# A change to a kernel

A Trainium2 kernel in raw Bass. Each change is traced through the code before it is run; then its result is given, and at the end why.

## The inputs

From the reference program:

~~~python
D_MODEL = 1024
BATCH = 1
SEQ = 512
DEPTH = 2
CHUNK = 64
CONV_W = 4
BR_W = 512
N_BRANCH = 3
DN_HEADS = 4
DN_DK = 128
DN_DV = 128
LRU_W = BR_W
LRU_BLOCKS = 8
LRU_BLK = LRU_W // LRU_BLOCKS
LRU_C = 8.0
LA_HEADS = 8
LA_HD = 64
LA_PAST = 8
LA_BAND = (LA_PAST + 1) * CHUNK
REL_CLIP = 128
MEM_LEN = 256
XA_HEADS = 4
XA_HD = D_MODEL // XA_HEADS
D_FF = 2816
ALPHA = (2 * DEPTH) ** 0.25
BETA = (8 * DEPTH) ** -0.25
LN_EPS = 1e-5
NORM_EPS = 1e-6
NEG_INF = -1e30
SPLITS = (DN_HEADS * DN_DK, DN_HEADS * DN_DK, DN_HEADS * DN_DV, DN_HEADS * DN_DV,
          DN_HEADS, DN_HEADS, LRU_W, LRU_W, LA_HEADS * LA_HD, LA_HEADS * LA_HD,
          LA_HEADS * LA_HD, N_BRANCH * D_MODEL)
N_IN = sum(SPLITS)
kernel_name = "hybrid_deltanet_rglru_chunkattn_deepnorm"
~~~

The reference program's inputs, by name, type and shape:

~~~text
x: float32 [1, 512, 1024]
mem: float32 [1, 256, 1024]
ln_g: float32 [2, 4, 1024]
ln_b: float32 [2, 4, 1024]
ffn_w12: float32 [2, 2, 1024, 5632]
ffn_w3: float32 [2, 2, 2816, 1024]
mix_w_in: float32 [2, 1024, 7688]
dn_conv_w: float32 [2, 4, 1536]
dn_a_log: float32 [2, 4]
dn_dt_bias: float32 [2, 4]
dn_norm_w: float32 [2, 128]
lru_conv_w: float32 [2, 4, 512]
lru_conv_b: float32 [2, 512]
lru_gate_w: float32 [2, 2, 8, 64, 64]
lru_gate_b: float32 [2, 2, 512]
lru_lambda: float32 [2, 512]
la_rel_bias: float32 [2, 8, 257]
w_branch: float32 [2, 3, 512, 1024]
mix_w_out: float32 [2, 1024, 1024]
xa_wq: float32 [2, 1024, 1024]
xa_wkv: float32 [2, 1024, 2048]
xa_wo: float32 [2, 1024, 1024]
~~~

## The kernel

This version passes the check below. Parts that the changes do not touch are left out, as marked.

~~~python
from contextlib import ExitStack, contextmanager
import numpy as np
import concourse.bass as bass
from concourse import mybir
F32 = mybir.dt.float32
F32R = mybir.dt.float32r
ALU = mybir.AluOpType
ACT = mybir.ActivationFunctionType
AX = mybir.AxisListType
P = 128
DEPTH = 2
SEQ = 512
DM = 1024
KD = DM // P
FF = 2816
KF = FF // P
# ... lines 17 to 19 left out
HA = 8
HDA = 64
# ... lines 22 to 25 left out
CH = SEQ // P
REL = 128
ALPHA = (2 * DEPTH) ** 0.25
LN_EPS = 1e-5
# ... lines 30 to 36 stand in the diff
PHASES = [("ffn_up0", 2 * KF, 2 * KF), ("ffn_down0", KD, 3 * KD), ("att_qk", 2 * KB, 2 * KB),
          ("att_v", CH, CH), ("lru_x", KB, KB), ("lru_g", KB, KB), ("mixer", 16 * HN, 13 * HN), ("mix_out", KD, KD), ("mem_k", KD, KD), ("x_qa", 4, 4),
          ("mem_v", 4, KD), ("x_qb", 4, 4), ("x_out", KD, KD), ("ffn_up1", 2 * KF, 2 * KF), ("ffn_down1", KD, 3 * KD)]
TILE0, UNIT0 = {}, {}
# ... lines 41 to 44 left out
TILES, UNITS = _t, _u
def mixer_tiles():
    tiles, unit = [], 0
    def add(kind, a, b, at=0, ends=True):
        nonlocal unit
        tiles.append((kind, a, b, unit, at))
        unit += ends
# ... lines 52 to 97 left out
    at = DN_PE.index((h, step))
    return min(FILL_END, 4 * PARTS[0] + FILL_LRU + sum(parts_before(*x) for x in DN_PE[:at + 1]))
def parts_before(h, step):
    return FILL_AHEAD.get((h, step), FILL.get(step, 0) if (h, step) in CORE else 0)
OWNER = {"ffn_up0": "d", "ffn_down0": "d", "att_qk": "a", "att_v": "a", "lru_x": "a", "lru_g": "a", "mixer": "both",
         "mix_out": "d", "mem_k": "a", "x_qa": "a", "mem_v": "a", "x_qb": "a", "x_out": "d",
         "ffn_up1": "d", "ffn_down1": "d"}
FREE_D, FREE_A = {}, {}
_d = _a = 0
for _name, _tiles, _units in PHASES:
    FREE_D[_name], FREE_A[_name] = _d, _a
    _d += {"d": _tiles, "a": 0, "both": MIXER_D[-1]}[OWNER[_name]]
    _a += {"a": _tiles, "d": 0, "both": MIXER_A[-1]}[OWNER[_name]]
FREED_D, FREED_A = _d, _a
P_LNG, P_LNB = 0, 4 * KD
# ... lines 113 to 120 left out
PAR = P_DT + 1
# ... lines 122 to 126 left out
X_VALUES_OUT = 2
X_QUERY_OUT = {4: 0, 5: 1, 7: 2, 9: 3}
X_OUT_AHEAD = {11: [(0, 0)], 12: [(1, 0)], 13: [(0, 1)], 14: [(1, 1)], 15: [(0, 2), (1, 2)]}
# ... lines 130 to 147 stand in the diff
        return ins.then_inc(self.sem, 1)
class Chain:
    def __init__(self, eng, handle):
        self.eng, self.sem, self.base, self.n = eng, handle, 0, 0
    def link(self, ins):
        self.n += 1
        ins.then_inc(self.sem, 1)
        self.eng.wait_ge(self.sem, self.base + self.n)
# ... lines 156 to 163 left out
def delta_steps(ahead, beside, core, tail, end):
    steps = [x for s in range(LEVELS) for x in beside(s, 0, -1)] + ahead(0)
# ... lines 166 to 175 left out
    steps = only(h, "v_turned", "kq", "inv0_turned")
# ... lines 177 to 195 left out
    steps = only(h, "t0", "c1", "qk", "q_dec")
# ... lines 197 to 221 left out
def trunk(nc, xT, memT, stream, par_d, ba_w_d, gate_w_d, table_d, const_d, ext_d, outT):
    with ExitStack() as ctx:
        def sem(name):
            return ctx.enter_context(nc.semaphore(name))
        def sb(name, shape, dt=F32, scope=ctx):
            return scope.enter_context(nc.sbuf_tensor(name, shape, dt))
        xf = sb("xf", [P, KD, SEQ])
        xh = sb("xh", [P, KD, SEQ], F32R)
        xl = sb("xl", [P, KD, SEQ], F32R)
        raw = sb("raw", [P, SLOTS, UNIT])
        wh = sb("wh", [P, SLOTS, UNIT], F32R)
        wl = sb("wl", [P, SLOTS, UNIT], F32R)
        const = sb("const", [P, CONST])
        par = sb("par", [P, PAR])
        sb("par_fill", [P, 40])
        tmp = [sb(f"tmp{n}", [P, SEQ]) for n in range(4)]
        y_sum = sb("y_sum", [P, SEQ])
        sq_sum = sb("sq_sum", [P, SEQ])
        ones = sb("ones", [P, P])
        mean_w = sb("mean_w", [P, P])
        eps_rms = sb("eps_rms", [P, 1])
        eps_l2 = sb("eps_l2", [P, 1])
        eps_0 = sb("eps_0", [P, 1])
        stat = sb("stat", [P, 5, CH])
        rooted = sb("rooted", [P, 1])
        rms_w = sb("rms_w", [P, 1])
        with ExitStack() as ffn:
            hh = sb("hh", [P, KF, SEQ], F32R, ffn)
            hl = sb("hl", [P, KF, SEQ], F32R, ffn)
# ... lines 251 to 266 left out
                bias = sb("bias", [P, HA, 2 * P], F32, att)
# ... lines 268 to 297 left out
        with ExitStack() as xa:
# ... lines 299 to 303 left out
            oh = sb("oh", [P, KD, SEQ], F32R, xa)
            ol = sb("ol", [P, KD, SEQ], F32R, xa)
# ... lines 306 to 313 left out
        ident = const[:, C_ID:C_ID + P]
# ... lines 315 to 320 left out
        const_loaded, par_loaded = sem("const_loaded"), sem("par_loaded")
        mix_par_loaded = [sem(f"mix_par_loaded{n}") for n in range(3)]
        ext_stored, bias_loaded, mem_loaded, out_stored = sem("ext_stored"), sem("bias_loaded"), sem("mem_loaded"), sem("out_stored")
        unit_loaded = [sem(f"unit_loaded{s}") for s in range(SLOTS)]
        hi_step, unit_split, unit_begun = sem("hi_step"), sem("unit_split"), sem("unit_begun")
        consts_set, waited_apart = sem("consts_set"), sem("waited_apart")
        acc_ready = Signal(sem("acc_ready"), TILES)
        freed_d = Signal(sem("freed_d"), FREED_D, start=4)
        freed_a = Signal(sem("freed_a"), FREED_A, start=4)
# ... lines 330 to 342 stand in the diff
        scores = Signal(sem("scores"), HA * CH)
        biased, row_max = Signal(sem("biased"), HA * CH), Signal(sem("row_max"), HA * CH)
        exps, probs = Signal(sem("exps"), HA * CH), Signal(sem("probs"), HA * CH)
        turned, turned_out = Signal(sem("turned"), HA * CH), Signal(sem("turned_out"), HA * CH)
        att_out = Signal(sem("att_out"), HA, start=1)
        yc_hi, yc_lo = Signal(sem("yc_hi"), KB), Signal(sem("yc_lo"), KB)
        lru_act, lru_dve = StepSignal(sem("lru_act"), LRU_ACT), StepSignal(sem("lru_dve"), LRU_DVE)
        lru_gates = Signal(sem("lru_gates"), 2 * KB)
        lam_arg, lam_exp, lam_ready = (Signal(sem(n), 1) for n in ("lam_arg", "lam_exp", "lam_ready"))
# ... lines 352 to 354 left out
        dn_pe, dn_act, dn_dve = (StepSignal(sem(n), steps) for n, steps in (("dn_pe", DN_PE), ("dn_act", DN_ACT), ("dn_dve", DN_DVE)))
        partial = Signal(sem("partial"), KD)
        merged, merged_hi, merged_lo = (Signal(sem(n), KD) for n in ("merged", "merged_hi", "merged_lo"))
        mem_hi, mem_lo = Signal(sem("mem_hi"), 1), Signal(sem("mem_lo"), 1)
        x_scores, x_row_max, x_exps, x_probs, x_turned, x_turned_out = (
            Signal(sem(n), HX * CH) for n in ("x_scores", "x_row_max", "x_exps", "x_probs", "x_turned", "x_turned_out"))
        x_att_out = Signal(sem("x_att_out"), 2 * HX, start=1)
        xo_hi, xo_lo = (Signal(sem(n), 2 * HX) for n in ("xo_hi", "xo_lo"))
        dve_step, act_step = sem("dve_step"), sem("act_step")
        acc = ctx.enter_context(nc.psum_tensor("acc", [P, 4, SEQ], F32))
        aux = ctx.enter_context(nc.psum_tensor("aux", [P, 4, SEQ], F32))
        B4, B5, B6, B7 = (aux[:, n, :] for n in range(4))
        def x_sc(n):
            return tmp[(n % 4) // 2][:, (n % 2) * MEM:(n % 2 + 1) * MEM]
        def tiles(bank):
            bank = bank[:, :]
            return bank.rearrange("p (c m) -> p c m", c=CH)
# ... lines 372 to 374 left out
        ROUNDS = DEPTH * UNITS // SLOTS
        block = ctx.enter_context(nc.Block())
        @block.sync
        def _(sp):
            x_rows = xT.rearrange("(k p) t -> p k t", p=P)
            for s in range(SLOTS):
                sp.dma_start(raw[:, s, :], stream[s]).then_inc(unit_loaded[s], 16)
                if s < 2:
                    half = slice(s * KD // 2, (s + 1) * KD // 2)
                    sp.dma_start(xf[:, half, :], x_rows[:, half, :]).then_inc(x_loaded[s], 16)
            with sp.Fori(1, ROUNDS) as i:
                for s in range(SLOTS):
                    sp.wait_ge(unit_split, i * SLOTS + (s - SLOTS + 1))
# ... lines 388 to 394 stand in the diff
        def _(pool):
            pool.dma_start(const[:, :], const_d).then_inc(const_loaded, 16)
            pool.memset(ones[:, :], 1.0).then_inc(consts_set, 1)
            pool.memset(mean_w[:, :], 1.0 / DM).then_inc(consts_set, 1)
            pool.memset(eps_rms[:, :], NORM_EPS).then_inc(consts_set, 1)
            pool.memset(eps_l2[:, :], 4 * NORM_EPS).then_inc(consts_set, 1)
            pool.memset(eps_0[:, :], 0.0).then_inc(consts_set, 1)
            pool.memset(rms_w[:, :], 4.0 / P).then_inc(consts_set, 1)
            def split(i, s):
                pool.tensor_scalar(wh[:, s, :], raw[:, s, :], 1.0, 0.0, ALU.mult, ALU.add).then_inc(hi_step, 1)
                pool.wait_ge(hi_step, i * SLOTS + (s + 1))
                pool.tensor_tensor(wl[:, s, :], raw[:, s, :], wh[:, s, :].bitcast(F32), ALU.subtract).then_inc(unit_split, 1)
# ... lines 407 to 415 left out
        def _(pe):
            def mm(out, w, x, start=True, stop=True):
                return pe.matmul(out, w, x, start=start, stop=stop, skip_group_check=True)
            def three(out, w_hi, w_lo, x_hi_, x_lo_, start, stop, begins=False, low_ready=None):
                first = mm(out, w_hi, x_hi_, start, False)
                if begins:
                    first.then_inc(unit_begun, 1)
                mm(out, w_lo, x_hi_, False, False)
                if low_ready is not None:
                    low_ready()
                return mm(out, w_hi, x_lo_, False, stop)
            def unit_here(layer, u):
                pe.wait_ge(unit_split, layer * UNITS + (u + 1))
            def unit(out, s, k_tiles, at, rhs, start, stop, ready=None, begins=True):
                for n, k in enumerate(k_tiles):
                    low_ready = None if ready is None else ready(k)
                    c = slice((at + n) * P, (at + n + 1) * P)
                    last = three(out, wh[:, s, c], wl[:, s, c], *rhs(k), start and n == 0,
                                 stop and n == len(k_tiles) - 1, begins=begins and n == 0, low_ready=low_ready)
                return last
            def of_x(k):
                return xh[:, k, :], xl[:, k, :]
            def halves_ready(l, hi, lo, at):
                def ready(k):
                    pe.wait_ge(hi.sem, hi.at(l, at + k + 1))
                    return lambda: pe.wait_ge(lo.sem, lo.at(l, at + k + 1))
                return ready
            def free_bank(l, name, t):
                sig, base = (freed_d, FREE_D[name]) if OWNER[name] == "d" else (freed_a, FREE_A[name])
                pe.wait_ge(sig.sem, sig.at(l, base) + t)
            def simple_tile(l, name, n, ready=None, cols=slice(0, SEQ), rhs=of_x, i=0):
# ... lines 447 to 455 stand in the diff
                    for n in range(4):
                        mm(acc[:, n, :], wh[:, n, k * P:(k + 1) * P], xl[:, k, :], False, False)
                low_ready = {}
                for k in range(together):
                    low_ready[k] = ready(k)
                    c = slice(k * P, (k + 1) * P)
                    for n in range(4):
                        if k == 0:
                            unit_here(l, UNIT0[name] + n)
                        first = mm(acc[:, n, :], wh[:, n, c], xh[:, k, :], k == 0, False)
                        if k == 0 and n == 0:
                            first.then_inc(unit_begun, 1)
                        mm(acc[:, n, :], wl[:, n, c], xh[:, k, :], False, False)
                    if k:
                        low_row(k - 1)
                low_row(together - 1)
                for n in range(4):
                    unit(acc[:, n, :], n, range(together, KD), together, of_x, False, True,
# ... lines 474 to 480 stand in the diff
                groups.append([(3, k) for k in range(together)])
                low_ready, low_waited = {}, set()
                for at, group in enumerate(groups + [[]]):
                    for n, k in group:
                        if n == 0:
                            low_ready[k] = ready(k)
# ... lines 487 to 489 left out
                        first = mm(acc[:, n, :], wh[:, n, c], xh[:, k, :], k == 0, False)
# ... lines 491 to 498 left out
                for n in range(4):
                    unit(acc[:, n, :], n, range(together, KD), together, of_x, False, True,
                         ready if n == 0 else None, begins=n > 0).then_inc(acc_ready.sem, 1)
            def out_projection(l, name, norm, tile, beside=None):
                with pe.Fori(0, KD // 4) as i:
                    for n in range(4):
                        free_bank(l, name, i * 4 + (n - 3))
# ... lines 506 to 529 stand in the diff
                    return unit(acc[:, n, :], n, range(KD), 0, rhs, True, True, ready if n == 0 else None)
# ... lines 531 to 537 stand in the diff
                inner_ready = halves_ready(l, inner_hi, inner_lo, which * KF)
                def tile(i, n):
# ... lines 540 to 551 stand in the diff
                for t in range(CH):
                    free_bank(l, "att_v", t - 3)
                for n in range(4):
                    unit_here(l, UNIT0["att_v"] + n)
                    for t in range(CH):
                        for m in range(2):
# ... lines 558 to 560 left out
                            first = mm(o, xh[:, k, tok], wh[:, n, c], k == 0, False)
# ... lines 562 to 888 left out
            def cross_attention(l):
# ... lines 890 to 920 left out
                for n in range(HX * CH):
# ... lines 922 to 929 left out
                        values(n // CH)
                    for tile, head in X_OUT_AHEAD.get(n, ()):
# ... lines 932 to 938 stand in the diff
                        free_bank(l, "x_out", n - 3)
# ... lines 940 to 946 stand in the diff
            pe.wait_ge(const_loaded, 16)
            with pe.Fori(0, DEPTH) as l:
# ... lines 949 to 961 left out
        HALF_STEP = 0.5 * 0.5 / ALPHA
# ... lines 963 to 965 left out
        def _(act):
            chain = Chain(act, act_step)
            def fn(out, in_, func, **kw):
                return act.activation(out, in_, func, **kw)
            def tile_ready(l, name, n):
                act.wait_ge(acc_ready.sem, acc_ready.at(l, TILE0[name] + 1) + n)
            def ffn_inner(l, which):
                up = f"ffn_up{which}"
                with act.Fori(0, KF // 2) as i:
                    for m in range(2):
                        tile_ready(l, up, i * 4 + 2 * m)
                        act.wait_ge(freed_d.sem, freed_d.at(l, FREE_D[up] + 2 * m) + i * 4)
                        fn(tmp[0][:, :], acc[:, 2 * m, :], ACT.Tanh, scale=0.5).then_inc(silu_th.sem, 1)
# ... lines 979 to 1003 stand in the diff
                for n in range(2 * KB):
                    tile_ready(l, "att_qk", n)
                    dst, scale = (aq[:, n, :], HDA ** -0.5) if n < KB else (ak[:, n - KB, :], 1.0)
                    fn(dst, acc[:, n % 4, :], ACT.Copy, scale=scale).then_inc(freed_a.sem, 1)
# ... lines 1008 to 1195 left out
                def split(d):
                    act.wait_ge(merged.sem, merged.at(l, d + 1))
                    fn(mh[:, d, :], xf[:, d, :], ACT.Copy).then_inc(merged_hi.sem, 1)
# ... lines 1199 to 1251 left out
            def mixer_loads(l):
# ... lines 1253 to 1255 left out
            act.sem_inc(freed_a.sem, 4)
            for k in range(KD):
# ... lines 1258 to 1268 stand in the diff
                act.dma_start(bias[:, :, :], bass.AP(tensor=ext_d.tensor, offset=0,
                                                     ap=[[1, P], [3 * P - 1, HA], [1, 2 * P]])).then_inc(bias_loaded, 16)
# ... lines 1271 to 1274 left out
                merge(l)
                memory_split(l)
# ... lines 1277 to 1284 stand in the diff
        @block.vector
        def _(dve):
            chain = Chain(dve, dve_step)
            link = chain.link
            tt_, ts_, stt_ = dve.tensor_tensor, dve.tensor_scalar, dve.scalar_tensor_tensor
            def tile_ready(l, name, n):
                dve.wait_ge(acc_ready.sem, acc_ready.at(l, TILE0[name] + 1) + n)
            def low(dst, whole, high):
                return tt_(dst, whole, high.bitcast(F32), ALU.subtract)
            def ffn_inner(l, which):
                up = f"ffn_up{which}"
                with dve.Fori(0, KF // 2) as i:
                    for m in range(2):
                        j = i * 2 + m
                        dve.wait_ge(silu_th.sem, silu_th.at(l, which * KF + 1) + j)
                        stt_(tmp[1][:, :], tmp[0][:, :], 1.0, acc[:, 2 * m, :], ALU.add, ALU.mult).then_inc(freed_d.sem, 1)
                        dve.wait_ge(freed_d.sem, freed_d.at(l, FREE_D[up] + 2 * m + 1) + i * 4)
                        tile_ready(l, up, i * 4 + (2 * m + 1))
                        tt_(tmp[2][:, :], tmp[1][:, :], acc[:, 2 * m + 1, :], ALU.mult).then_inc(freed_d.sem, 1)
# ... lines 1304 to 1350 stand in the diff
                link(tt_(t, e, t, ALU.mult))
                link(tt_(u, t, t, ALU.mult))
                link(ts_(e, u, 1.0 / 15, None, ALU.mult))
                for k in range(6, 0, -1):
                    link(stt_(e, e, 1.0 / (2 * k + 1), u, ALU.add, ALU.mult))
# ... lines 1356 to 1626 left out
                            done(dve.tensor_copy(state[:, :], B7[:, 0:P]), h, "s0")
# ... lines 1628 to 1668 left out
            dve.sem_inc(freed_d.sem, 4)
            dve.wait_ge(consts_set, 6)
            dve.wait_ge(const_loaded, 16)
            for k in range(KD):
                dve.wait_ge(x_hi.sem, k + 1)
# ... lines 1674 to 1681 stand in the diff
                delta(l)
                merge(l)
                dve.wait_ge(mem_hi.sem, mem_hi.at(l, 1))
                low(mel[:, :, :], mraw[:, :, :], meh[:, :, :]).then_inc(mem_lo.sem, 1)
# ... lines 1686 to 1693 stand in the diff
def pack(x, mem, ln_g, ln_b, ffn_w12, ffn_w3, mix_w_in, dn_conv_w, dn_a_log, dn_dt_bias, dn_norm_w, lru_conv_w,
         lru_conv_b, lru_gate_w, lru_gate_b, lru_lambda, la_rel_bias, w_branch, mix_w_out, xa_wq, xa_wkv, xa_wo):
    A = np.asarray
# ... lines 1697 to 1712 left out
    stream, par, ba, gw = [], [], [], []
# ... lines 1714 to 1726 left out
        for kind, a, b, _, at in MIXER:
# ... lines 1728 to 1766 left out
def kernel(**inputs):
# ... lines 1768 to 1771 left out
    ins = {n: nc.dram_tensor(n, a.shape, mybir.dt.from_np(a.dtype), kind="ExternalInput").ap() for n, a in arrays.items()}
# ... lines 1773 to 1778 left out
~~~

## The check

Each version is built for the chip and then run in the instruction-level simulator with its race detector on. The run must end, and the outputs must be finite and agree with the reference within bounds. A version can fail by a data race, a semaphore race, a deadlock, NaN or inf, wrong values, a read of memory that it has not written, or a refusal by the build. The simulator fills memory that was never written with NaN and refuses most reads of bytes that still belong to an earlier tile.

## Change 1, to the kernel above

~~~diff
--- before.py
+++ after.py
@@ -30,7 +30,7 @@
 NORM_EPS = 1e-6
 NEG = -1e30
 LRU_C = 8.0
-LAYER_LINKS = 189
+LAYER_LINKS = 211
 UNIT = 1024
 SLOTS = 4
 LEVELS = 7
@@ -130,18 +130,44 @@
 X_AHEAD = 2
 C_ID, C_CAUSAL, C_FLIP, C_LEVEL = 0, P, 2 * P, 3 * P
 CONST = (3 + LEVELS) * P
+HALF = SEQ // 2
+SPLIT = {0: (KD - 1,), 1: (), 2: (KD - 3, KD - 2, KD - 1), 3: ()}
+def halves_of(norm):
+    return (0, 1) if SPLIT[norm] else (None,)
+def tokens(half):
+    return slice(0, SEQ) if half is None else slice(half * HALF, (half + 1) * HALF)
+def chunks(half):
+    return range(CH) if half is None else range(half * CH // 2, (half + 1) * CH // 2)
+def tile_steps(norm):
+    whole = [(norm, d, None) for d in range(KD) if d not in SPLIT[norm]]
+    return whole + [(norm, d, half) for half in halves_of(norm) for d in SPLIT[norm]]
+def tile_before(norm, d, half):
+    return norm, d - 1, half if d - 1 in SPLIT[norm] else None
+LN_TILES = [x for norm in range(4) for x in tile_steps(norm)]
+LN_ADDS = [x for x in LN_TILES if x[1]]
+LN_SQ_ADDS = [x for x in LN_ADDS if x[1] < KD - 1]
+LN_AHEAD = [x for x in LN_TILES if x[2] == 0]
+LN_STATS = [(norm, half) for norm in range(4) for half in halves_of(norm)]
+LN_RATES = [(norm, half, x) for norm, half in LN_STATS for x in range(2)]
+LN_ROWS = [(norm, half, d) for norm, half in LN_STATS for d in range(KD)]
+LN_ORDER = {
+    0: ["s0", "r0", 0, 1, 2, "t7", 3, "s1", 4, "r1", 5, 6, 7],
+    2: ["s0", "r0", 0, "t5", 1, "t6", 2, 3, "t7", 4, "s1", 5, "r1", 6, 7]}
+SUMS_AT, SPREAD_AT = 5, 13
 class Signal:
     def __init__(self, handle, per_layer, start=0):
         self.sem, self.per_layer, self.start = handle, per_layer, start
     def at(self, layer, n):
         return layer * self.per_layer + (self.start + n)
 class StepSignal:
-    def __init__(self, handle, steps):
-        self.sem, self.steps, self.next = handle, steps, 0
+    def __init__(self, handle, steps, start=0):
+        self.sem, self.steps, self.next, self.start = handle, steps, 0, start
         self.place = {step: n for n, step in enumerate(steps)}
         assert len(self.place) == len(steps)
-    def after(self, layer, *step):
-        return layer * len(self.steps) + (self.place[step] + 1)
+    def after(self, layer, *step, back=0):
+        return layer * len(self.steps) + (self.start + self.place[step] + 1 - back * len(self.steps))
+    def before(self, layer):
+        return layer * len(self.steps) + self.start
     def done(self, ins, *step):
         assert self.steps[self.next % len(self.steps)] == step, (step, self.steps[self.next % len(self.steps)])
         self.next += 1
@@ -330,13 +356,15 @@
         silu_th = Signal(sem("silu_th"), 2 * KF)
         inner_hi = Signal(sem("inner_hi"), 2 * KF)
         inner_lo = Signal(sem("inner_lo"), 2 * KF)
-        y_sq = Signal(sem("y_sq"), 4 * KD)
-        y_added, sq_added = (Signal(sem(n), 4 * n_) for n, n_ in (("y_added", KD - 1), ("sq_added", KD - 2)))
-        means_ready, sums_ready, x_whole = Signal(sem("means_ready"), 4), Signal(sem("sums_ready"), 4), Signal(sem("x_whole"), KD)
-        variance, deviation = Signal(sem("variance"), 4), Signal(sem("deviation"), 4)
-        rate_ready, rate_spread = Signal(sem("rate_ready"), 8), Signal(sem("rate_spread"), 8)
-        centred, affine = Signal(sem("centred"), 4 * KD), Signal(sem("affine"), 4 * KD)
-        x_hi, x_lo = Signal(sem("x_hi"), 4 * KD, KD), Signal(sem("x_lo"), 4 * KD, KD)
+        y_sq, y_added = StepSignal(sem("y_sq"), LN_TILES), StepSignal(sem("y_added"), LN_ADDS)
+        sq_added = StepSignal(sem("sq_added"), LN_SQ_ADDS)
+        ahead_ready, ahead_evicted = (StepSignal(sem(n), LN_AHEAD) for n in ("ahead_ready", "ahead_evicted"))
+        means_ready, sums_ready, variance, deviation = (
+            StepSignal(sem(n), LN_STATS) for n in ("means_ready", "sums_ready", "variance", "deviation"))
+        rate_ready, rate_spread = (StepSignal(sem(n), LN_RATES) for n in ("rate_ready", "rate_spread"))
+        x_whole = Signal(sem("x_whole"), KD)
+        centred, affine = (StepSignal(sem(n), LN_ROWS) for n in ("centred", "affine"))
+        x_hi, x_lo = (StepSignal(sem(n), LN_ROWS, start=KD) for n in ("x_hi", "x_lo"))
         ext_padded = Signal(sem("ext_padded"), 1)
         bias_flipped, bias_copied = Signal(sem("bias_flipped"), 4), Signal(sem("bias_copied"), 4)
         bias_masked = Signal(sem("bias_masked"), 1)
@@ -388,7 +416,7 @@
                     sp.dma_start(raw[:, s, :], stream[i * SLOTS + s]).then_inc(unit_loaded[s], 16)
             out_rows = outT.rearrange("(k p) t -> p k t", p=P)
             for d in range(KD):
-                sp.wait_ge(affine.sem, affine.at(DEPTH - 1, 3 * KD + d + 1))
+                sp.wait_ge(affine.sem, affine.after(DEPTH - 1, 3, None, d))
                 sp.dma_start(out_rows[:, d, :], xf[:, d, :]).then_inc(out_stored, 16)
             sp.wait_ge(out_stored, KD * 16)
         @block.gpsimd
@@ -447,9 +475,102 @@
                 free_bank(l, name, i * 4 + (n - 3))
                 unit_here(l, i * 4 + (UNIT0[name] + n))
                 unit(acc[:, n % 4, cols], n % SLOTS, range(KD), 0, rhs, True, True, ready).then_inc(acc_ready.sem, 1)
+            def normed(l, norm, half=None):
+                back = 1 if norm < 0 else 0
+                def ready(k):
+                    step = norm % 4, half, k
+                    pe.wait_ge(x_hi.sem, x_hi.after(l, *step, back=back))
+                    return lambda: pe.wait_ge(x_lo.sem, x_lo.after(l, *step, back=back))
+                return ready
+            def x_half(half):
+                return lambda k: (xh[:, k, tokens(half)], xl[:, k, tokens(half)])
+            def first_pairs(l, name, half, ready, groups, behind, slots=True):
+                low_ready, low_waited = {}, set()
+                for at, group in enumerate(groups + [[]]):
+                    for n, k in group:
+                        if n == 0:
+                            low_ready[k] = ready(k)
+                        if k == 0 and half != 1:
+                            unit_here(l, UNIT0[name] + n)
+                        c = slice(k * P, (k + 1) * P)
+                        first = mm(acc[:, n, tokens(half)], wh[:, n, c], xh[:, k, tokens(half)], k == 0, False)
+                        if k == 0 and n == 0 and half != 1:
+                            first.then_inc(unit_begun, 1)
+                        mm(acc[:, n, tokens(half)], wl[:, n, c], xh[:, k, tokens(half)], False, False)
+                    for n, k in groups[at - 1] if at else []:
+                        if k not in low_waited:
+                            low_waited.add(k)
+                            low_ready[k]()
+                        mm(acc[:, n, tokens(half)], wh[:, n, k * P:(k + 1) * P], xl[:, k, tokens(half)], False, k == KD - 1)
+                    if at in behind:
+                        behind[at](l)
+            def first_rows(l, name, half, ready, together):
+                for n in range(4):
+                    unit(acc[:, n, tokens(half)], n, range(together, KD), together, x_half(half), False, True,
+                         ready if n == 0 else None, begins=n > 0).then_inc(acc_ready.sem, 1)
+            def first_halves(l, name, norm):
+                free_bank(l, name, 0)
+                last_unit = 3
+                groups = [[(n, k) for n in range(3)] for k in range(last_unit)]
+                groups.append([(n, last_unit) for n in range(3)] + [(3, k) for k in range(last_unit + 1)])
+                groups += [[(n, k) for n in range(4)] for k in range(last_unit + 1, KD)]
+                first_pairs(l, name, 0, normed(l, norm - 1, 0), groups,
+                            {1: lambda l: half_sums(l, norm - 1, 1), 5: lambda l: half_spread(l, norm - 1, 1)})
+                together = KD - 2
+                ready = normed(l, norm - 1, 1)
+                first_pairs(l, name, 1, ready, [[(n, k) for n in range(4)] for k in range(together)], {})
+                first_rows(l, name, 1, ready, together)
+            def half_sums(l, norm, half):
+                pe.wait_ge(sq_added.sem, sq_added.after(l, *tile_before(norm, KD - 1, half)))
+                for n, c in enumerate(chunks(half)):
+                    mm(aux[:, n, half:half + 1], sq_sum[:, c * P:(c + 1) * P], mean_w[:, 0:1], True, False)
+                pe.wait_ge(y_added.sem, y_added.after(l, norm, KD - 1, half))
+                for n, c in enumerate(chunks(half)):
+                    last = mm(aux[:, 2, HALF + n:HALF + n + 1], y_sum[:, c * P:(c + 1) * P], mean_w[:, 0:1])
+                means_ready.done(last, norm, half)
+                pe.wait_ge(y_sq.sem, y_sq.after(l, norm, KD - 1, half))
+                for n, c in enumerate(chunks(half)):
+                    last = mm(aux[:, n, half:half + 1], tmp[3][:, c * P:(c + 1) * P], mean_w[:, 0:1], False, True)
+                sums_ready.done(last, norm, half)
+            def half_spread(l, norm, half):
+                for x in range(2):
+                    pe.wait_ge(rate_ready.sem, rate_ready.after(l, norm, half, x))
+                    for c in chunks(half):
+                        last = mm(aux[:, 2 + x, c * P:(c + 1) * P], stat[:, 3 + x, c:c + 1].broadcast_to([P, P]), ident)
+                    rate_spread.done(last, norm, half, x)
+            def split_tiles(l, name, norm, pieces):
+                tiles_ = SPLIT[norm]
+                for half in range(2):
+                    steps = [(d, u, k, at, ready) for d in tiles_ for u, k, at, ready in pieces(d)]
+                    for n, (d, u, k, at, ready) in enumerate(steps):
+                        opens = n == 0 or steps[n - 1][0] != d
+                        new_unit = n == 0 or steps[n - 1][1] != u
+                        closes = n == len(steps) - 1 or steps[n + 1][0] != d
+                        if opens and half == 0:
+                            free_bank(l, name, d - 3)
+                        if new_unit and half == 0:
+                            unit_here(l, u)
+                        if ready is not None and half == 0:
+                            ready(k)()
+                        c = slice(at * P, (at + 1) * P)
+                        w, o = u % SLOTS, acc[:, d % 4, tokens(half)]
+                        hi, lo = (x[:, k, tokens(half)] for x in inner_of(name))
+                        last = three(o, wh[:, w, c], wl[:, w, c], hi, lo, opens, closes,
+                                     begins=new_unit and (half == 0) == (n == 0))
+                        if closes:
+                            if half == 0:
+                                ahead_ready.done(last, norm, d, 0)
+                            else:
+                                last.then_inc(acc_ready.sem, 1)
+                        if half == 1 and n == SUMS_AT:
+                            half_sums(l, norm, 0)
+                        if half == 1 and n == SPREAD_AT:
+                            half_spread(l, norm, 0)
+            def inner_of(name):
+                return (oh, ol) if name == "x_out" else (hh, hl)
             def first_four(l, name, norm):
                 free_bank(l, name, 0)
-                ready = halves_ready(l, x_hi, x_lo, (norm - 1) * KD)
+                ready = normed(l, norm - 1)
                 together = KD - 2
                 def low_row(k):
                     low_ready[k]()
@@ -474,7 +595,7 @@
                          ready if n == 0 else None, begins=n > 0).then_inc(acc_ready.sem, 1)
             def first_by_arrival(l, name, norm):
                 free_bank(l, name, 0)
-                ready = halves_ready(l, x_hi, x_lo, (norm - 1) * KD)
+                ready = normed(l, norm - 1)
                 together = KD - 2
                 early = [(n, k) for n in range(3) for k in range(together)]
                 groups = [[(n, k) for n, k in early if max(2 * n, k) == at] for at in range(together)]
@@ -506,24 +627,24 @@
                         tile(i, n).then_inc(acc_ready.sem, 1)
                 norm_sums(l, norm, beside)
             def norm_sums(l, norm, beside=None):
-                pe.wait_ge(sq_added.sem, sq_added.at(l, (norm + 1) * (KD - 2)))
+                pe.wait_ge(sq_added.sem, sq_added.after(l, norm, KD - 2, None))
                 for c in range(CH):
                     mm(aux[:, c, 0:1], sq_sum[:, c * P:(c + 1) * P], mean_w[:, 0:1], True, False)
-                pe.wait_ge(y_added.sem, y_added.at(l, (norm + 1) * (KD - 1)))
+                pe.wait_ge(y_added.sem, y_added.after(l, norm, KD - 1, None))
                 for c in range(CH):
                     last = mm(acc[:, 3, c:c + 1], y_sum[:, c * P:(c + 1) * P], mean_w[:, 0:1])
-                last.then_inc(means_ready.sem, 1)
-                pe.wait_ge(y_sq.sem, y_sq.at(l, (norm + 1) * KD))
+                means_ready.done(last, norm, None)
+                pe.wait_ge(y_sq.sem, y_sq.after(l, norm, KD - 1, None))
                 for c in range(CH):
                     last = mm(aux[:, c, 0:1], tmp[3][:, c * P:(c + 1) * P], mean_w[:, 0:1], False, True)
-                last.then_inc(sums_ready.sem, 1)
+                sums_ready.done(last, norm, None)
                 if beside is not None:
                     beside(l)
                 for n in range(2):
-                    pe.wait_ge(rate_ready.sem, rate_ready.at(l, 2 * norm + n + 1))
+                    pe.wait_ge(rate_ready.sem, rate_ready.after(l, norm, None, n))
                     for c in range(CH):
                         last = mm(aux[:, 2 + n, c * P:(c + 1) * P], stat[:, 3 + n, c:c + 1].broadcast_to([P, P]), ident)
-                    last.then_inc(rate_spread.sem, 1)
+                    rate_spread.done(last, norm, None, n)
             def one_unit(l, name, rhs, ready):
                 def tile(i, n):
                     unit_here(l, i * 4 + (UNIT0[name] + n))
@@ -531,7 +652,7 @@
                 return tile
             def ffn(l, which, norm):
                 up, down = f"ffn_up{which}", f"ffn_down{which}"
-                (first_four if which else first_by_arrival)(l, up, norm)
+                (first_halves if which else first_by_arrival)(l, up, norm)
                 with pe.Fori(1, KF // 2) as i:
                     for n in range(4):
                         simple_tile(l, up, n, i=i)
@@ -540,12 +661,20 @@
                     parts = [range(0, 8), range(8, 16), range(16, KF)]
                     for m, ks in enumerate(parts):
                         unit_here(l, i * 12 + (UNIT0[down] + 3 * n + m))
-                        last = unit(acc[:, n, :], (3 * n + m) % SLOTS, ks, 0, lambda k: (hh[:, k, :], hl[:, k, :]),
+                        last = unit(acc[:, n % 4, :], (3 * n + m) % SLOTS, ks, 0, lambda k: (hh[:, k, :], hl[:, k, :]),
                                     m == 0, m == 2, inner_ready if n == 0 else None)
                     return last
-                out_projection(l, down, norm, tile)
+                if not SPLIT[norm]:
+                    out_projection(l, down, norm, tile)
+                    return
+                for n in range(KD - 1):
+                    free_bank(l, down, n - 3)
+                    tile(0, n).then_inc(acc_ready.sem, 1)
+                def pieces(d):
+                    return [(UNIT0[down] + 3 * d + k // 8, k, k % 8, None) for k in range(KF)]
+                split_tiles(l, down, norm, pieces)
             def attention(l):
-                first_four(l, "att_qk", 1)
+                first_halves(l, "att_qk", 1)
                 ba_product(l)
                 for n in range(KB, 2 * KB):
                     simple_tile(l, "att_qk", n)
@@ -932,7 +1061,7 @@
                         out_ahead(l, tile, head)
             def x_out_projection(l):
                 done = 2 * (HX - 1)
-                for n in range(KD):
+                for n in range(KD - len(SPLIT[2])):
                     if n < X_AHEAD:
                         last = unit(acc[:, n, :], n, range(done, KD), done, of_o, False, True, o_ready(l), begins=n > 0)
                     else:
@@ -940,7 +1069,7 @@
                         unit_here(l, UNIT0["x_out"] + n)
                         last = unit(acc[:, n % 4, :], n % SLOTS, range(KD), 0, of_o, True, True)
                     last.then_inc(acc_ready.sem, 1)
-                norm_sums(l, 2)
+                split_tiles(l, "x_out", 2, lambda d: [(UNIT0["x_out"] + d, k, k, None) for k in range(KD)])
             pe.sem_inc(att_out.sem, 1)
             pe.sem_inc(x_att_out.sem, 1)
             pe.wait_ge(consts_set, 6)
@@ -979,25 +1108,47 @@
                         act.wait_ge(freed_d.sem, freed_d.at(l, FREE_D[up] + 2 * m + 2) + i * 4)
                         fn(hh[:, i * 2 + m, :], tmp[2][:, :], ACT.Copy).then_inc(inner_hi.sem, 1)
             def out_projection(l, name, norm):
-                for d in range(KD):
-                    act.wait_ge(freed_d.sem, freed_d.at(l, FREE_D[name] + 1 + d))
+                def square(d, half):
+                    if half == 0:
+                        act.wait_ge(ahead_evicted.sem, ahead_evicted.after(l, norm, d, 0))
+                    else:
+                        act.wait_ge(freed_d.sem, freed_d.at(l, FREE_D[name] + 1 + d))
                     if d >= 2:
-                        act.wait_ge(sq_added.sem, sq_added.at(l, norm * (KD - 2) + d - 1))
-                    fn(tmp[3][:, :] if d else sq_sum[:, :], xf[:, d, :], ACT.Square).then_inc(y_sq.sem, 1)
+                        act.wait_ge(sq_added.sem, sq_added.after(l, *tile_before(norm, d, half)))
+                    t = tokens(half)
+                    y_sq.done(fn((tmp[3] if d else sq_sum)[:, t], xf[:, d, t], ACT.Square), norm, d, half)
+                for _, d, half in tile_steps(norm):
+                    if half != 1:
+                        square(d, half)
                 fn(rooted[:, :], eps_l2[:, :], ACT.Sqrt, bias=eps_0[:, :])
-            def layer_norm(l, norm, beside=None, loads=None):
-                act.wait_ge(variance.sem, variance.at(l, norm + 1))
-                fn(stat[:, 2, :], stat[:, 2, :], ACT.Sqrt, bias=eps_0[:, :]).then_inc(deviation.sem, 1)
+                return square
+            def layer_norm(l, norm, beside=None, loads=None, square=None):
+                def root(half):
+                    cs = slice(chunks(half)[0], chunks(half)[-1] + 1)
+                    act.wait_ge(variance.sem, variance.after(l, norm, half))
+                    deviation.done(fn(stat[:, 2, cs], stat[:, 2, cs], ACT.Sqrt, bias=eps_0[:, :]), norm, half)
+                def row(d, half):
+                    t = tokens(half)
+                    act.wait_ge(centred.sem, centred.after(l, norm, half, d))
+                    c = norm * KD + d
+                    affine.done(fn(xf[:, d, t], xf[:, d, t], ACT.Identity, scale=par[:, P_LNG + c:P_LNG + c + 1],
+                                   bias=par[:, P_LNB + c:P_LNB + c + 1]), norm, half, d)
+                    act.wait_ge(affine.sem, affine.after(l, norm, half, d))
+                    x_hi.done(fn(xh[:, d, t], xf[:, d, t], ACT.Copy), norm, half, d)
+                root(halves_of(norm)[0])
                 if loads is not None:
                     loads(l)
                 act.wait_ge(par_loaded, l * 16 + 16)
+                if SPLIT[norm]:
+                    for step in LN_ORDER[norm][2:]:
+                        if step == "s1":
+                            root(1)
+                        elif isinstance(step, int):
+                            row(step, 0)
+                        elif step[0] == "t":
+                            square(int(step[1]), 1)
                 for d in range(KD):
-                    act.wait_ge(centred.sem, centred.at(l, norm * KD + d + 1))
-                    c = norm * KD + d
-                    fn(xf[:, d, :], xf[:, d, :], ACT.Identity, scale=par[:, P_LNG + c:P_LNG + c + 1],
-                       bias=par[:, P_LNB + c:P_LNB + c + 1]).then_inc(affine.sem, 1)
-                    act.wait_ge(affine.sem, affine.at(l, norm * KD + d + 1))
-                    fn(xh[:, d, :], xf[:, d, :], ACT.Copy).then_inc(x_hi.sem, 1)
+                    row(d, halves_of(norm)[-1])
                     if beside is not None:
                         beside(l, d)
             def attention(l):
@@ -1258,11 +1409,11 @@
                 act.wait_ge(x_loaded[2 * k // KD], 16)
                 fn(xh[:, k, :], xf[:, k, :], ACT.Copy).then_inc(x_hi.sem, 1)
             with act.Fori(0, DEPTH) as l:
-                act.wait_ge(x_hi.sem, x_hi.at(l, 0))
+                act.wait_ge(x_hi.sem, x_hi.before(l))
                 act.dma_start(par[:, :], par_d[l]).then_inc(par_loaded, 16)
                 ffn_inner(l, 0)
-                out_projection(l, "ffn_down0", 0)
-                layer_norm(l, 0, loads=mixer_loads)
+                square = out_projection(l, "ffn_down0", 0)
+                layer_norm(l, 0, loads=mixer_loads, square=square)
                 act.wait_ge(ext_padded.sem, ext_padded.at(l, 1))
                 act.dma_start(ext_d, ext[:, :]).then_inc(ext_stored, 16)
                 act.wait_ge(ext_stored, l * 16 + 16)
@@ -1277,8 +1428,8 @@
                 out_projection(l, "mix_out", 1)
                 layer_norm(l, 1, keys_out)
                 cross_attention(l)
-                out_projection(l, "x_out", 2)
-                layer_norm(l, 2)
+                square = out_projection(l, "x_out", 2)
+                layer_norm(l, 2, square=square)
                 ffn_inner(l, 1)
                 out_projection(l, "ffn_down1", 3)
                 layer_norm(l, 3)
@@ -1304,47 +1455,89 @@
                         dve.wait_ge(inner_hi.sem, inner_hi.at(l, which * KF + 1) + j)
                         low(hl[:, j, :], tmp[2][:, :], hh[:, j, :]).then_inc(inner_lo.sem, 1)
             def out_projection(l, name, norm, factor, parts=False):
-                for d in range(KD):
+                def tile(d, half):
+                    t = tokens(half)
                     if parts:
                         tt_(xf[:, d, :], xh[:, d, :].bitcast(F32), xl[:, d, :].bitcast(F32), ALU.add).then_inc(x_whole.sem, 1)
                         dve.wait_ge(x_whole.sem, x_whole.at(l, 1) + d)
-                    tile_ready(l, name, d)
-                    stt_(xf[:, d, :], acc[:, d % 4, :], factor, xf[:, d, :], ALU.mult, ALU.add).then_inc(freed_d.sem, 1)
+                    if half == 0:
+                        dve.wait_ge(ahead_ready.sem, ahead_ready.after(l, norm, d, 0))
+                    else:
+                        tile_ready(l, name, d)
+                    evicted = stt_(xf[:, d, t], acc[:, d % 4, t], factor, xf[:, d, t], ALU.mult, ALU.add)
+                    if half == 0:
+                        ahead_evicted.done(evicted, norm, d, 0)
+                    else:
+                        evicted.then_inc(freed_d.sem, 1)
                     if d == 0:
-                        continue
-                    dve.wait_ge(freed_d.sem, freed_d.at(l, FREE_D[name] + 1 + d))
+                        return
+                    if half == 0:
+                        dve.wait_ge(ahead_evicted.sem, ahead_evicted.after(l, norm, d, 0))
+                    else:
+                        dve.wait_ge(freed_d.sem, freed_d.at(l, FREE_D[name] + 1 + d))
+                    before = tile_before(norm, d, half)
                     if d >= 2:
-                        dve.wait_ge(y_added.sem, y_added.at(l, norm * (KD - 1) + d - 1))
-                    tt_(y_sum[:, :], xf[:, 0, :] if d == 1 else y_sum[:, :], xf[:, d, :], ALU.add).then_inc(y_added.sem, 1)
+                        dve.wait_ge(y_added.sem, y_added.after(l, *before))
+                    y_added.done(tt_(y_sum[:, t], xf[:, 0, t] if d == 1 else y_sum[:, t], xf[:, d, t], ALU.add), norm, d, half)
                     if d == KD - 1:
-                        continue
-                    dve.wait_ge(y_sq.sem, y_sq.at(l, norm * KD + d + 1))
+                        return
+                    dve.wait_ge(y_sq.sem, y_sq.after(l, norm, d, half))
                     if d >= 2:
-                        dve.wait_ge(sq_added.sem, sq_added.at(l, norm * (KD - 2) + d - 1))
-                    tt_(sq_sum[:, :], sq_sum[:, :], tmp[3][:, :], ALU.add).then_inc(sq_added.sem, 1)
-            def layer_norm(l, norm):
-                dve.wait_ge(means_ready.sem, means_ready.at(l, norm + 1))
-                dve.wait_ge(sums_ready.sem, sums_ready.at(l, norm + 1))
-                link(dve.tensor_copy(stat[:, 0, :], acc[:, 3, 0:CH]))
-                link(tt_(stat[:, 1, :], stat[:, 0, :], stat[:, 0, :], ALU.mult))
-                link(stt_(stat[:, 2, :], stat[:, 1, :], -1.0, aux[:, :, 0:1].rearrange("p c a -> p (c a)"), ALU.mult, ALU.add))
-                ts_(stat[:, 2, :], stat[:, 2, :], 0.0, LN_EPS / ALPHA ** 2, ALU.max, ALU.add).then_inc(variance.sem, 1)
-                dve.wait_ge(deviation.sem, deviation.at(l, norm + 1))
-                dve.reciprocal(stat[:, 3, :], stat[:, 2, :]).then_inc(rate_ready.sem, 1)
-                dve.wait_ge(rate_ready.sem, rate_ready.at(l, 2 * norm + 1))
-                tt_(stat[:, 4, :], stat[:, 0, :], stat[:, 3, :], ALU.mult).then_inc(rate_ready.sem, 1)
-                def split(d):
-                    dve.wait_ge(x_hi.sem, x_hi.at(l, norm * KD + d + 1))
-                    low(xl[:, d, :], xf[:, d, :], xh[:, d, :]).then_inc(x_lo.sem, 1)
-                dve.wait_ge(rate_spread.sem, rate_spread.at(l, 2 * norm + 1))
+                        dve.wait_ge(sq_added.sem, sq_added.after(l, *before))
+                    sq_added.done(tt_(sq_sum[:, t], sq_sum[:, t], tmp[3][:, t], ALU.add), norm, d, half)
+                for _, d, half in tile_steps(norm):
+                    if half != 1:
+                        tile(d, half)
+                return tile
+            def layer_norm(l, norm, tile=None):
+                def sums(half):
+                    cs = slice(chunks(half)[0], chunks(half)[-1] + 1)
+                    mean, sq = ((acc[:, 3, 0:CH], aux[:, :, 0:1]) if half is None else
+                                (aux[:, 2, HALF:HALF + CH // 2], aux[:, 0:CH // 2, half:half + 1]))
+                    dve.wait_ge(means_ready.sem, means_ready.after(l, norm, half))
+                    dve.wait_ge(sums_ready.sem, sums_ready.after(l, norm, half))
+                    link(dve.tensor_copy(stat[:, 0, cs], mean))
+                    link(tt_(stat[:, 1, cs], stat[:, 0, cs], stat[:, 0, cs], ALU.mult))
+                    link(stt_(stat[:, 2, cs], stat[:, 1, cs], -1.0, sq.rearrange("p c a -> p (c a)"), ALU.mult, ALU.add))
+                    variance.done(ts_(stat[:, 2, cs], stat[:, 2, cs], 0.0, LN_EPS / ALPHA ** 2, ALU.max, ALU.add), norm, half)
+                def rates_of(half):
+                    cs = slice(chunks(half)[0], chunks(half)[-1] + 1)
+                    dve.wait_ge(deviation.sem, deviation.after(l, norm, half))
+                    rate_ready.done(dve.reciprocal(stat[:, 3, cs], stat[:, 2, cs]), norm, half, 0)
+                    dve.wait_ge(rate_ready.sem, rate_ready.after(l, norm, half, 0))
+                    rate_ready.done(tt_(stat[:, 4, cs], stat[:, 0, cs], stat[:, 3, cs], ALU.mult), norm, half, 1)
+                def split(d, half):
+                    t = tokens(half)
+                    dve.wait_ge(x_hi.sem, x_hi.after(l, norm, half, d))
+                    x_lo.done(low(xl[:, d, t], xf[:, d, t], xh[:, d, t]), norm, half, d)
+                def row(d, half):
+                    t = tokens(half)
+                    if d == 0:
+                        dve.wait_ge(rate_spread.sem, rate_spread.after(l, norm, half, 0))
+                    link(tt_(xf[:, d, t], xf[:, d, t], B6[:, t], ALU.mult))
+                    if d == 0:
+                        dve.wait_ge(rate_spread.sem, rate_spread.after(l, norm, half, 1))
+                    centred.done(tt_(xf[:, d, t], xf[:, d, t], B7[:, t], ALU.subtract), norm, half, d)
+                    if d >= 1:
+                        split(d - 1, half)
+                if SPLIT[norm]:
+                    for step in LN_ORDER[norm]:
+                        if isinstance(step, int):
+                            row(step, 0)
+                        elif step[0] == "s":
+                            sums(int(step[1]))
+                        elif step[0] == "r":
+                            rates_of(int(step[1]))
+                        else:
+                            tile(int(step[1]), 1)
+                    split(KD - 1, 0)
+                else:
+                    sums(None)
+                    rates_of(None)
+                last = halves_of(norm)[-1]
                 for d in range(KD):
-                    link(tt_(xf[:, d, :], xf[:, d, :], B6, ALU.mult))
-                    if d == 0:
-                        dve.wait_ge(rate_spread.sem, rate_spread.at(l, 2 * norm + 2))
-                    tt_(xf[:, d, :], xf[:, d, :], B7, ALU.subtract).then_inc(centred.sem, 1)
-                    if d >= 1:
-                        split(d - 1)
-                split(KD - 1)
+                    row(d, last)
+                split(KD - 1, last)
             def softplus(out, x, e, t, u, n_rows):
                 link(ts_(t, e, 2.0, None, ALU.add))
                 link(dve.reciprocal(t, t))
@@ -1674,8 +1867,8 @@
                 low(xl[:, k, :], xf[:, k, :], xh[:, k, :]).then_inc(x_lo.sem, 1)
             with chain.loop(DEPTH, LAYER_LINKS) as l:
                 ffn_inner(l, 0)
-                out_projection(l, "ffn_down0", 0, HALF_STEP)
-                layer_norm(l, 0)
+                tile = out_projection(l, "ffn_down0", 0, HALF_STEP)
+                layer_norm(l, 0, tile)
                 dve.wait_ge(par_loaded, l * 16 + 16)
                 attention(l)
                 rg_lru(l)
@@ -1686,8 +1879,8 @@
                 out_projection(l, "mix_out", 1, GATE_STEP, parts=True)
                 layer_norm(l, 1)
                 cross_attention(l)
-                out_projection(l, "x_out", 2, 1.0 / ALPHA)
-                layer_norm(l, 2)
+                tile = out_projection(l, "x_out", 2, 1.0 / ALPHA)
+                layer_norm(l, 2, tile)
                 ffn_inner(l, 1)
                 out_projection(l, "ffn_down1", 3, HALF_STEP)
                 layer_norm(l, 3)
~~~

### Trace

**Step 1. Hunks in order.**
- `LAYER_LINKS` goes 189 → 211.
- Step lists `LN_*`, `SPLIT`, `LN_ORDER`, `SUMS_AT`, `SPREAD_AT` are new. `StepSignal` gains `start`, `back` and `before`.
- Norm semaphores become `StepSignal`s. `ahead_ready` and `ahead_evicted` are new.
- SP waits on `affine.after(DEPTH - 1, 3, None, d)`.
- PE: `normed`, `first_pairs`, `first_rows`, `first_halves`, `half_sums` (aux banks 0, 1, 2), `half_spread` (aux banks 2, 3) and `split_tiles` (acc bank halves) are new. `first_four` and `first_by_arrival` use `normed`.
- PE: `norm_sums` waits are renamed. `ffn`, `attention` and `x_out_projection` are rerouted.
- ACT: `out_projection` returns `square`. `layer_norm` runs by halves, with `mixer_loads` after the first root.
- DVE: `out_projection` returns `tile`. `layer_norm` follows `LN_ORDER`.

**Step 2. Link count.** The old norm has 3 + 8 = 11 links, 44 per layer. Now norms 0 and 2 have 2·3 + 16 = 22 each, and norms 1 and 3 have 11 each: 66. The difference of 22 equals 211 − 189.

**Step 3. Step order and values.** `LN_ROWS` holds 16 + 8 + 16 + 8 = 48 entries. For `normed(l, -1)`, step (3, None, k) has place 40 + k, so `after` gives 48l + 8 + 41 + k − 48 = 48l + 1 + k: k = 0 at l = 0 needs 1, the startup increment. `before(l)` is 48l + 8. ACT squares norm 2 as 0..4, 5/6/7 half 0, then 5/6/7 half 1, matching `LN_TILES`. DVE adds follow the same order, so the assert in `done` holds.

**Step 4. Weight units.** Could `unit_begun` be miscounted? `begins=new_unit and (half == 0) == (n == 0)` signals the first unit in half 0 and the other two in half 1, giving 3. The third unit U+2 takes the slot of U−2, whose reads ended before U−1 began, so loading is not blocked. `UNIT0` is 44 for ffn_down0, and the printed lengths before x_out are multiples of 4, so `u % SLOTS` equals the old slot. `first_halves` signals unit 0 in half 0 and units 1..3 in `first_rows`. Counts agree.

**Step 5. Accumulator reuse.** att_qk waits only on `freed_a`, while tile 7 half 1 in bank 3 is evicted by DVE. Banks 0..2 are safe: `half_sums(0)` waited for y_added (0, 7, 0), after tiles 4..6. Bank 3 opens in group 3, after `half_sums(1)` in `behind[1]` waited for y_added (0, 7, 1), which follows the eviction. For ffn_up1, `free_bank(l, name, 0)` on `freed_d` covers all of x_out.

**Step 6. Written bits.** Half 1's start matmul clears the whole bank's bits, yet half 0 of that bank has received all its terms by then. In `half_sums` the open groups lie in banks 0 and 1 and the means in bank 2, so none clears another's bits.

**Step 7. Deadlock, norm 0.** DVE runs s0, r0, rows 0, 1, 2, t7, 3, s1. PE gives sums(0) at n = 5 and spread(0) at n = 13 of half 1, then acc_ready for t7. ACT squares (7, 1) after row 2, and PE's `half_sums(1)` comes after group 1, needing rows 0 and 1 and low 0. ACT's root(1) follows row 3, and r1 follows row 4. PE's spread(1) after group 5 needs high row 5 and low row 4, given by DVE's row 5. No cycle. In norm 2, t5 needs only PE work already issued, t6 and t7 need PE work that has no wait before it after `half_spread(0)`, and all three need ACT squares in the same order. The last trip reads `split(KD - 1, 0)` before half 1's row 0, which is fine too.

**Step 8. SBUF halves.** tmp[3], y_sum, sq_sum and stat are cut by token half or chunk. `square(5, 1)` waits for sq_added (2, 4, None), the last reader of tmp[3][256:]. PE meanwhile reads columns 0:256, which are disjoint. xh and xl rows written early are not operands of the running products, which read hh/hl or oh/ol.

**Step 9. `mixer_loads`.** It runs after `root(halves_of(norm)[0])`. Formerly variance implied that every ffn_down0 matmul was done. Now variance (0, 0) implies only steps n ≤ 5 of half 1. PE still has `hh[:, 6..21, 256:512]` and hl to read. hh and hl take 2·22·512·4 = 90112 bytes in the `ffn` scope, and other scopes may reuse that space. The destinations and allocations are left out, so whether the three loads hit these bytes cannot be settled.

**Step 10. Same bank, PE against DVE: ahead tiles.** After half 0 of d = 7, `ahead_ready.done(last, norm, d, 0)` lets DVE run `stt_(xf[:, d, t], acc[:, d % 4, t], ...)` on acc[:, 3, 0:256]. PE's next instruction for norm 0 writes acc[:, 3, 256:512], with no wait on `ahead_evicted`; the first wait on DVE comes at n = 5. PE's write and DVE's read therefore run in one bank on all quadrants with no order. The Trainium skill's PSUM page says any two engines in one bank and quadrant at once collide, disjoint columns included, and that guarding must be by bank, not by address.

**Step 11. Same bank: aux.** `half_sums(1)` writes `aux[:, 2, HALF + n]` once t7's y_added arrives. DVE then reaches row 3 and reads `B6[:, 0:256]`, the same bank 2, and nothing orders the two. `half_spread(1)` writes banks 2 and 3, columns 256:512, after r1, while DVE runs rows 5..7 of half 0 reading B6 and B7. A line closing these was sought: inside `half_spread(1)` PE waits only on `rate_ready`, and DVE takes its next `rate_spread` wait in row 0 of half 1, after the reads. They stay open. Bytes are disjoint, so a purely byte-wise detector would not object.

**Step 12. Weighing.** Counts, step orders, weight slots and waits close, and no cycle appears. What is left is the unordered same-bank PE write and DVE read of steps 10 and 11, met first at ffn_down0 tile 7 of layer 0, and the moved load of step 9, which may overwrite hh or hl. Both are data races. The forecast is a data race, most likely the bank conflict in acc bank 3. The uncertainty is whether disjoint columns of one bank count in the check.

Verdict before the run: it fails with a data race (chance of passing: 42 in 100).

### Result

The version failed with a data race.

~~~text
PsumBankConflict: PSUM bank conflict (core 0): DVE READ(acc) and the earlier PE WRITE(acc) both use PSUM bank 3, partitions 0-31, and nothing orders them: the earlier instruction is PE instruction #1602 and engine DVE is only synchronized with PE instructions through #1584.
Prior Instruction I-1228 :  PE Matmult out=[dt.float32@acc_set+1792:[[2048, 128], [1, 256]]] in=[dt.float32r@hl_set+2816:[[11264, 128], [1, 256]], dt.float32r@wh_set+1664:[[4096, 128], [1, 128]]] start_tensor_calc=False stop_tensor_calc=False tile_size=(128, 128) tile_position=(0, 0) 
Current Instruction I-9740 : DVE TensorScalarPtr wait:S[ahead_ready]>=R[DVE_tmp_9737] out=[dt.float32@xf_set+3584:[[4096, 128], [1, 256]]] in=[dt.float32@acc_set+1536:[[2048, 128], [1, 256]], 0.17677669529663687, dt.float32@xf_set+3584:[[4096, 128], [1, 256]]] op0=AluOpType.mult reverse0=False op1=AluOpType.add reverse1=False apply_transpose=False is_tensor_scalar_addr=False is_scalar_tensor_tensor=True is_tensor_tensor_scan=False negate_second_output=False  update:S[ahead_evicted]++1
~~~

## Trying a fix

Step 10 found this: DVE reads `acc_set+1536` (bank 3), while PE #1602 writes `acc_set+1792`; `ahead_ready` orders only through #1584, eighteen matmuls earlier. PE needs `ahead_evicted` before each half 1. Step 11's aux conflicts need separate banks; step 9's loads likely need `root(1)`.

~~~diff
--- before.py
+++ after.py
@@ -523,10 +523,10 @@
             def half_sums(l, norm, half):
                 pe.wait_ge(sq_added.sem, sq_added.after(l, *tile_before(norm, KD - 1, half)))
+                pe.wait_ge(y_added.sem, y_added.after(l, norm, KD - 1, half))
+                for n, c in enumerate(chunks(half)):
+                    last = mm(aux[:, n, 2 + half:3 + half], y_sum[:, c * P:(c + 1) * P], mean_w[:, 0:1])
+                means_ready.done(last, norm, half)
                 for n, c in enumerate(chunks(half)):
                     mm(aux[:, n, half:half + 1], sq_sum[:, c * P:(c + 1) * P], mean_w[:, 0:1], True, False)
-                pe.wait_ge(y_added.sem, y_added.after(l, norm, KD - 1, half))
-                for n, c in enumerate(chunks(half)):
-                    last = mm(aux[:, 2, HALF + n:HALF + n + 1], y_sum[:, c * P:(c + 1) * P], mean_w[:, 0:1])
-                means_ready.done(last, norm, half)
                 pe.wait_ge(y_sq.sem, y_sq.after(l, norm, KD - 1, half))
                 for n, c in enumerate(chunks(half)):
@@ -537,5 +537,6 @@
                     pe.wait_ge(rate_ready.sem, rate_ready.after(l, norm, half, x))
                     for c in chunks(half):
-                        last = mm(aux[:, 2 + x, c * P:(c + 1) * P], stat[:, 3 + x, c:c + 1].broadcast_to([P, P]), ident)
+                        last = mm(aux[:, x if half == 1 else 2 + x, c * P:(c + 1) * P],
+                                  stat[:, 3 + x, c:c + 1].broadcast_to([P, P]), ident)
                     rate_spread.done(last, norm, half, x)
             def split_tiles(l, name, norm, pieces):
@@ -549,4 +550,6 @@
                         if opens and half == 0:
                             free_bank(l, name, d - 3)
+                        if opens and half == 1:
+                            pe.wait_ge(ahead_evicted.sem, ahead_evicted.after(l, norm, d, 0))
                         if new_unit and half == 0:
                             unit_here(l, u)
@@ -1137,6 +1140,4 @@
                     x_hi.done(fn(xh[:, d, t], xf[:, d, t], ACT.Copy), norm, half, d)
                 root(halves_of(norm)[0])
-                if loads is not None:
-                    loads(l)
                 act.wait_ge(par_loaded, l * 16 + 16)
                 if SPLIT[norm]:
@@ -1144,4 +1145,6 @@
                         if step == "s1":
                             root(1)
+                            if loads is not None:
+                                loads(l)
                         elif isinstance(step, int):
                             row(step, 0)
@@ -1494,5 +1497,6 @@
                     cs = slice(chunks(half)[0], chunks(half)[-1] + 1)
                     mean, sq = ((acc[:, 3, 0:CH], aux[:, :, 0:1]) if half is None else
-                                (aux[:, 2, HALF:HALF + CH // 2], aux[:, 0:CH // 2, half:half + 1]))
+                                (aux[:, 0:CH // 2, 2 + half:3 + half].rearrange("p c a -> p (c a)"),
+                                 aux[:, 0:CH // 2, half:half + 1]))
                     dve.wait_ge(means_ready.sem, means_ready.after(l, norm, half))
                     dve.wait_ge(sums_ready.sem, sums_ready.after(l, norm, half))
@@ -1515,8 +1519,8 @@
                     if d == 0:
                         dve.wait_ge(rate_spread.sem, rate_spread.after(l, norm, half, 0))
-                    link(tt_(xf[:, d, t], xf[:, d, t], B6[:, t], ALU.mult))
+                    link(tt_(xf[:, d, t], xf[:, d, t], (B4 if half == 1 else B6)[:, t], ALU.mult))
                     if d == 0:
                         dve.wait_ge(rate_spread.sem, rate_spread.after(l, norm, half, 1))
-                    centred.done(tt_(xf[:, d, t], xf[:, d, t], B7[:, t], ALU.subtract), norm, half, d)
+                    centred.done(tt_(xf[:, d, t], xf[:, d, t], (B5 if half == 1 else B7)[:, t], ALU.subtract), norm, half, d)
                     if d >= 1:
                         split(d - 1, half)
~~~

PE now enters a bank's second half only after its first eviction. Half 1's statistics and spreads use aux banks 0 and 1, apart from B6 and B7 under half 0's rows; `rate_ready` and row 7's `x_hi` order their reuse. Means are finished before each square group opens, so no written bit is lost. The new wait needs no later PE work, and link counts stay 211. The main risk is a hidden overlap in left-out lines. Chance of passing: 77 in 100.

The patched version passed the check.

The run confirms that the patched version passes; it was not run on a chip. The patch cures the bank conflict and keeps the halves. In norm 0 it gives up the overlap of tile 7's eviction with half 1's first matmuls, and the early `mixer_loads`. Moving these guesses at left-out lines, and no run tested that hunk or the aux hunks alone. "PE needs `ahead_evicted`" is too strong: another free bank for half 1 would also serve.

## Why change 1 failed

The rule is in the message and in the Trainium skill's PSUM page: two engines in one bank and quadrant at once collide, even at disjoint columns. The old eviction was safe because DVE read a bank only after the whole tile's `acc_ready`, and PE wrote it again only after a wait that follows the eviction: `free_bank` for a later tile, or `y_added` before `norm_sums` writes the means to acc bank 3. By that page a chip is harmed when the accesses overlap: error 1004, with mostly wrong data read. Not run on a chip.

The trace in hindsight. The forecast was right. Step 10 decided it. The result settles step 12's doubt: disjoint columns of one bank do count.

Step 12's "Both are data races" goes beyond step 9, which said the moved load "cannot be settled". It rests on left-out lines and stays open, since the patched version moves the loads back behind `root(1)` untested alone. Step 4's "printed lengths before x_out are multiples of 4" rests on `KB` and `HN`, whose definitions are left out.

Step 11's second fault, the unordered use of aux banks 2 and 3, is real by the code, though no run reported it. Its "rows 5..7" is one row too wide: before `half_spread(1)` PE has waited in group 5 for the high part of row 5, which follows DVE's reads of B6 and B7 in that row, so only rows 6 and 7 are unordered with it. The patched version lacks it: half 1's sums and spreads use aux banks 0 and 1, while half 0's rows still read B6 and B7.

To carry over. When a PSUM tile is split into column halves so that one half is evicted while the matmul fills the other, check that the halves lie in different banks or that PE waits for the eviction; disjoint columns of one bank do not keep two engines apart.
